# A change to a kernel

A Trainium2 kernel in raw Bass. Each change is traced through the code before it is run; then its result is given, and at the end why.

## The inputs

From the reference program:

~~~python
D_MODEL = 1024
BATCH = 1
SEQ = 256
DEPTH = 2
N_MIXERS = 4
PLE_DIM = 256
ALPHA = (2 * DEPTH) ** 0.25
BETA_INIT = (8 * DEPTH) ** -0.25
LN_EPS = 1e-5
GM_CHUNK = 128
GM_WIDTH = 2 * D_MODEL
GM_GROUPS = 8
FOX_HEADS = 16
FOX_HEAD_DIM = D_MODEL // FOX_HEADS
FOX_BLOCK = 128
GDN_HEADS = 8
GDN_DK = 128
GDN_DV = 128
GDN_CONV = 4
GDN_CHUNK = 64
SSD_INNER = 2 * D_MODEL
SSD_HEAD_DIM = 64
SSD_HEADS = SSD_INNER // SSD_HEAD_DIM
SSD_GROUPS = 4
SSD_STATE = 128
SSD_CONV = 4
SSD_CHUNK = 64
D_FF = 3584
N_EXPERTS = 8
TOP_K = 2
N_LAYERS_PER_MIXER = tuple((DEPTH - m + N_MIXERS - 1) // N_MIXERS for m in range(N_MIXERS))
N_DENSE = (DEPTH + 1) // 2
N_MOE = DEPTH // 2
kernel_name = "hybrid_interleaved_gmlp_fox_gdn_ssd_moe"
~~~

The reference program's inputs, by name, type and shape:

~~~text
x: float32 [1, 256, 1024]
p: float32 [2, 1, 256, 256]
ln_g: float32 [2, 2, 1024]
ln_b: float32 [2, 2, 1024]
gm_w_in: float32 [1, 1024, 4096]
gm_b_in: float32 [1, 4096]
gm_ln_g: float32 [1, 2048]
gm_ln_b: float32 [1, 2048]
gm_w_s: float32 [1, 8, 128, 128]
gm_b_s: float32 [1, 8, 128]
gm_w_out: float32 [1, 2048, 1024]
fox_w_in: float32 [1, 1024, 3088]
fox_b_f: float32 [1, 16]
fox_w_out: float32 [1, 1024, 1024]
gdn_w_in: float32 [0, 1024, 4112]
gdn_conv_w: float32 [0, 4, 3072]
gdn_a_log: float32 [0, 8]
gdn_dt_bias: float32 [0, 8]
gdn_norm_g: float32 [0, 128]
gdn_w_out: float32 [0, 1024, 1024]
ssd_w_in: float32 [0, 1024, 5152]
ssd_conv_w: float32 [0, 4, 3072]
ssd_conv_b: float32 [0, 3072]
ssd_dt_bias: float32 [0, 32]
ssd_a_log: float32 [0, 32]
ssd_d: float32 [0, 32]
ssd_norm_g: float32 [0, 2048]
ssd_w_out: float32 [0, 2048, 1024]
ffn_w_gate: float32 [1, 1024, 3584]
ffn_w_up: float32 [1, 1024, 3584]
ffn_w_down: float32 [1, 3584, 1024]
moe_w_router: float32 [1, 1024, 8]
moe_w_gate: float32 [1, 8, 1024, 3584]
moe_w_up: float32 [1, 8, 1024, 3584]
moe_w_down: float32 [1, 8, 3584, 1024]
ple_w_gate: float32 [2, 1024, 1024]
ple_b_gate: float32 [2, 1024]
ple_w_proj: float32 [2, 256, 1024]
~~~

## The kernel

This version passes the check below. Parts that the changes do not touch are left out, as marked.

~~~python
from contextlib import ExitStack
import concourse.bass as bass
from concourse import mybir
F32 = mybir.dt.float32
F32R = mybir.dt.float32r
BF16 = mybir.dt.bfloat16
I32 = mybir.dt.int32
ALU = mybir.AluOpType
ACT = mybir.ActivationFunctionType
AX = mybir.AxisListType.X
P = 128
W = 512
RAW = 6
SPL = 3
RING = 16
PANEL = 1792
CAP = 96
G3 = 32
FEW = 2
CUT = 64
LN_EPS = 1e-5
def build_trunk(nc, x, p, ln_g, ln_b, gm_w_in, gm_b_in, gm_ln_g, gm_ln_b, gm_w_s, gm_b_s, gm_w_out,
                fox_w_in, fox_b_f, fox_w_out, ffn_w_gate, ffn_w_up, ffn_w_down,
                moe_w_router, moe_w_gate, moe_w_up, moe_w_down, ple_w_gate, ple_b_gate, ple_w_proj, out):
    _, S, D = x.shape
    DEPTH = p.shape[0]
    PD = p.shape[3]
    T = S // P
    KD = D // P
    GW = gm_w_out.shape[1]
    GG = gm_w_s.shape[1]
    GC = GW // GG
    H = fox_b_f.shape[1]
    DH = D // H
    FA = DH + 2
    F = ffn_w_down.shape[1]
    NE = moe_w_router.shape[2]
# ... lines 38 to 42 left out
    N_GIN = 2 * GW // W
# ... lines 44 to 53 left out
    NPAN = F // PANEL
    QTR = PANEL // 4
    CH = PANEL // P
    SLOT = PANEL
    X_BLK = 24
    N_RING = NE * NPAN * X_BLK
    CYC = N_RING // RING
    ROUNDS = -(-S // CAP)
    NQ = CAP * 4
    assert N_RING % RING == 0 and F % PANEL == 0 and QTR == CH * G3 and RING * SLOT == (RAW + 2 * SPL + 2) * 4 * W
    assert ROUNDS * CAP >= S and CAP == 3 * G3
    BIG = NE - FEW
    assert CUT == 2 * G3
    def cut_to(e):
        return CUT if e >= BIG else CAP
# ... lines 69 to 95 stand in the diff
        return (6, 7) if narrow(b) else (6, 7, 0)
# ... lines 97 to 99 left out
    GATE_BANKS = (2, 3, 5, 4)
# ... lines 101 to 103 left out
    ROWS = BIG * CAP + FEW * CUT
# ... lines 105 to 109 left out
    cursor = [base]
    def at(name, shape, dt, offset=None):
        size = 4
        for n in shape[1:]:
            size *= n
        if offset is None:
            offset = cursor[0]
            cursor[0] += (size + 31) // 32 * 32
        return nc.alloc_sbuf_tensor_at(name, shape, dt, offset=offset), offset + (size + 31) // 32 * 32
# ... lines 119 to 122 left out
    ring, _ = at("ring", [P, RING, SLOT], F32, ring_at)
    raw_at = cursor[0]
    raw = keep("raw", [P, RAW, 4, W])
# ... lines 126 to 131 stand in the diff
    par_b = keep("par_b", [P, 4, D])
    xl, _ = at("xl", [P, T, D], F32R, par_b_at)
    par_a = cursor[0]
    b_in, end_a = at("b_in", [P, 2 * GW], F32)
    ln0, _ = at("ln0", [P, 4, D], F32, par_a)
    oth, nxt = at("oth", [P, KD // 2, S], F32R, par_a)
    otl, nxt = at("otl", [P, KD // 2, S], F32R, nxt)
    pn1, nxt = at("pn1", [P, T, PD], F32, nxt)
    pth1, nxt = at("pth1", [P, PD // P, S], F32R, nxt)
# ... lines 141 to 147 stand in the diff
    nxt = max(nxt, e_nxt)
# ... lines 149 to 155 stand in the diff
    iota_at = cursor[0]
    iota_i = keep("iota_i", [P, P], I32)
    iota = keep("iota", [P, P])
# ... lines 159 to 161 left out
    upper_b, nxt = at("upper_b", [P, P], BF16, mask_at)
    ones_b, _ = at("ones_b", [P, P], BF16, mask_at + 2 * P)
# ... lines 164 to 204 left out
    slots_e, w_nxt = at("slots_e", [P, T, NE], F32, w_nxt)
# ... lines 206 to 215 left out
    slots = keep("slots", [P, T, ROUNDS * NE])
# ... lines 217 to 226 left out
    u, nxt = at("u", [P, T, GW], F32, ph)
    v, nxt = at("v", [P, T, GW], F32, nxt)
    ws_raw, _ = at("ws_raw", [P, GG, P], F32, ph)
    ws_t, end = at("ws_t", [P, GG, P], F32, nxt)
    acc, nxt = at("acc", [P, T, D], F32, ph)
    xh, _ = at("xh", [P, T, D], F32R, ph)
    bth, nxt = at("bth", [P, 4, S], F32R, nxt)
    btl, nxt = at("btl", [P, 4, S], F32R, nxt)
    ptl1, _ = at("ptl1", [P, PD // P, S], F32R, nxt + 4 * W)
    sg, nxt = at("sg", [P, T, W], F32, nxt)
    hb, nxt = at("hb", [P, T, W], F32, nxt)
    per_layer = nxt
    spare, _ = at("spare", [P, 2, 4, W], F32R, ph + 4 * T * D)
    assert ph + 4 * T * D + 4 * 8 * W == per_layer
    end = max(end, nxt)
    xt, nxt = at("xt", [P, 2, KD, NQ], F32, ph + 4 * T * D)
    rows_in, _ = at("rows_in", [P, 3, D], F32, ph + 4 * T * D)
# ... lines 244 to 248 left out
    pn0, nxt = at("pn0", [P, T, PD], F32, per_layer)
    pth, nxt = at("pth", [P, PD // P, S], F32R, nxt)
    ptl, nxt = at("ptl", [P, PD // P, S], F32R, nxt)
    turned_hb, _ = at("turned_hb", [P, 4, S], F32, nxt)
    bth2, half_pp = at("bth2", [P, 4, S], F32R, nxt)
    btl2, _ = at("btl2", [P, 4, S], F32R, half_pp)
    pp0, nxt = at("pp0", [P, T, D], F32, nxt)
    end = max(end, nxt)
    sig = acc
    q_nat, nxt = at("q_nat", [P, T, H, FA], F32, ph)
    k_nat, nxt = at("k_nat", [P, T, H, FA], F32, nxt)
    v_nat, nxt = at("v_nat", [P, T, D], F32, nxt)
    qk_t, nxt = at("qk_t", [P, 2, 2 * S], F32, nxt)
    prob, nxt = at("prob", [P, 3, 3 * P], F32, nxt)
    prob_t, nxt = at("prob_t", [P, 2, 3 * P], F32, nxt)
# ... lines 264 to 268 left out
    ps = [nc.alloc_psum_tensor(f"ps{i}", [P, W], F32) for i in range(8)]
# ... lines 270 to 272 left out
    raw_landed2 = [sem(f"raw_landed2_{i}") for i in range(4)]
    streams = [dict(hi=sem(f"hi_split{i}"), lo=sem(f"lo_split{i}"), used=sem(f"used{i}"),
                    tp=sem(f"tp_filled{i}"), tp_hi=sem(f"tp_hi{i}"), tp_lo=sem(f"tp_lo{i}"),
                    var=sem(f"ln_var{i}"), std=sem(f"ln_std{i}"), h=sem(f"h_ready{i}"),
                    gb=sem(f"gate_biased{i}"), gs=sem(f"gate_sigmoid{i}"))
               for i in range(2)]
# ... lines 279 to 346 left out
    xh_ready = sem("xh_ready")
    xl_ready = sem("xl_ready")
# ... lines 349 to 351 left out
    every_ready = sem("every_ready")
    gx_full = sem("gx_full")
    gx_act = sem("gx_act")
    gx_dve = sem("gx_dve")
# ... lines 356 to 369 left out
    last_gate = sem("last_gate")
    proj_copied = sem("proj_copied")
# ... lines 372 to 385 left out
    NB = NE * NPAN
# ... lines 387 to 404 left out
    block = whole.enter_context(nc.Block())
# ... lines 406 to 416 left out
        for i, nb in enumerate(GIN_ORDER):
# ... lines 418 to 433 left out
        def block_loads(first, g0, gate, up, j, skip=0):
# ... lines 435 to 441 left out
        def swiglu_loads(first, g0, gate, up, down, headed=False):
# ... lines 443 to 454 left out
        for nb in range(2):
            for half in range(2):
                load(cols(ple_w_gate[0], nb * W, half))
        for nb in range(N_FIN):
# ... lines 459 to 526 left out
    def _(pool):
        step = [0]
# ... lines 529 to 576 left out
        def norms(dst, layer, s):
            for n in range(2):
                bcast(dst[:, 2 * n, :], ln_g[layer, n], s)
                bcast(dst[:, 2 * n + 1, :], ln_b[layer, n], s)
        pool.wait_ge(gm_biased, 2 * N_GIN)
# ... lines 582 to 591 stand in the diff
        pool.dma_start(pn1[:, :, :], p[1, 0].rearrange("(m p) n -> p m n", p=P)).then_inc(pn_landed[1], 16)
# ... lines 593 to 597 left out
        def gather_rows(first, rows):
            for i in range(2 * T):
                if i == 3:
                    pool.wait_ge(rows_added, first + 1)
# ... lines 602 to 609 left out
        with pool.If(pool.value_load(cnt_i[0:1, 0:1], min_val=0, max_val=S + CAP - CUT) > CAP):
            pool.wait_ge(rows_ready, 2)
# ... lines 612 to 619 stand in the diff
        def round_hi(g, times=1):
            slot, ss = g % RAW, g % SPL
            act.wait_ge(raw_landed[slot], 16 * (g // RAW + 1))
            if g >= SPL:
                act.wait_ge(s0["used"], g - SPL + 1)
            nc.scalar.copy(split[:, ss, 0], raw[:, slot]).then_inc(s0["hi"], times)
        def gate_hi(n):
            act.wait_ge(raw_landed2[n], 16)
# ... lines 628 to 634 left out
        def tp_hi(dst, n=W, which=0):
            st = streams[which]
# ... lines 637 to 640 left out
        def stream_t(dst, q, m):
            return dst[:, 4 * q:4 * q + 4, m * P:(m + 1) * P]
        def ln_sqrt(k, which=0, m=slice(None)):
            act.wait_ge(streams[which]["var"], k)
            nc.scalar.activation(std[:, m], var[:, m], ACT.Sqrt).then_inc(streams[which]["std"], 1)
        def stream_hi(which=0):
# ... lines 647 to 649 left out
        def norm_sqrt(k, m, which=0):
            ln_sqrt((0 if which else 1 + (k - 1) * T) + m + 1, which, slice(m, m + 1))
        def tile_hi(m, which=0):
            for q in range(2):
                tp_hi(stream_t(hth, q, m), W, which)
# ... lines 655 to 742 left out
        def ple(g0, ready, last):
            st = streams[0]
            for nb in range(2):
# ... lines 746 to 749 left out
                for m in range(T):
                    act.wait_ge(st["gb"], nb * T + m + 1)
                    part = sig[:, m, nb * W:(nb + 1) * W]
# ... lines 753 to 758 stand in the diff
                for nb in range(2):
                    pieces = 2 if nb == 1 and m == T - 1 else 1
                    for i in range(pieces):
                        act.wait_ge(st["gb"], 2 * m + nb + i + 1)
                        part = sig[:, m, nb * W + i * (W // pieces):nb * W + (i + 1) * (W // pieces)]
                        nc.scalar.activation(part, part, ACT.Sigmoid).then_inc(st["gs"], 1)
# ... lines 765 to 773 left out
        def small_out(times, bank, n, tok=slice(0, S)):
# ... lines 775 to 780 left out
        def fin_out(i):
            act.wait_ge(s0["used"], G_FIN + 2 * i + 2)
            what, half = FIN_COLS[i] // 2, FIN_COLS[i] % 2
            for m in range(T):
                bank = ps[((i + 1) % 2 * 2 if i < 3 else 0) + m]
                if what < 2:
                    dst = (q_nat, k_nat)[what][:, m, half * (H // 2):(half + 1) * (H // 2), 0:DH]
# ... lines 788 to 850 left out
        nc.scalar.copy(xh[:, 0, :], h[:, 0, :]).then_inc(xh_ready, 1)
        tile_hi(1)
        act.wait_ge(s0["h"], H_NORM3 + 2 * T)
# ... lines 854 to 868 stand in the diff
        def store(e, ready, reuse, copied, row):
            b = FINISHED.index(e) % 2
# ... lines 871 to 873 left out
            if e >= BIG:
                nc.scalar.copy(y_out[:, b, 0:W], ps[5][:, :]).then_inc(y_copied, 2)
# ... lines 876 to 880 left out
            nc.scalar.copy(y_out[:, b, 0:W], ps[2][:, :]).then_inc(y_copied, 1)
            nc.scalar.copy(y_out[:, b, W:W + 2 * P], ps[3][:, 0:2 * P]).then_inc(y_copied, 1)
            act.wait_ge(y_copied, copied)
            act.dma_start(table[bass.ds(row, CAP), 0:3 * 2 * P], y_out[0:CAP, b, :]).then_inc(y_stored[b], 16)
            act.dma_start(table[bass.ds(row, CAP), 3 * 2 * P:D].rearrange("(g p) n -> p g n", g=3),
# ... lines 886 to 892 stand in the diff
                if b or r is not None:
                    act.wait_ge(bt_ready, hid0 + b)
                banks = gate_banks(b)
# ... lines 896 to 905 stand in the diff
                    done = ORDER[b - 1][0]
                    n = FINISHED.index(done)
                    store(done, used0 + (G_MOE + down_at(b - 1) + 8),
                          None if r is None and n < 2 else store0 + 32 * (n // 2),
                          copy0 + 2 * (n + 1), row0 + (1 + first_row(done)))
# ... lines 911 to 917 stand in the diff
        most = act.value_load(cnt_i[0:1, 0:1], min_val=0, max_val=S + CAP - CUT)
        experts(None, range(NB - 1))
        with act.If(most > CAP):
            experts(None, [NB - 1])
            act.wait_ge(rows_added, 2 * T)
            with act.Fori(1, ROUNDS) as r:
                store(NE - 1, act.snap(G_MOE + r * N_RING), act.snap(r * (32 * NE // 2) - 32), act.snap(r * (2 * NE)),
                      act.snap(r * ROWS - (CUT - 1)))
                for b in range(2):
# ... lines 927 to 933 stand in the diff
            for m in range(T):
                nc.scalar.mul(acc[:, m, :], h[:, m, :], ALPHA).then_inc(acc_init, 1)
        with act.If(most <= CAP):
# ... lines 937 to 950 stand in the diff
        s0 = streams[0]
        step = [0, 0]
        def seq(ins, which=0):
            s = (dve_step, dve_step2)[which]
            step[which] += 1
            ins.then_inc(s, 1)
            dve.wait_ge(s, step[which])
        def rest_lo(g, times=1):
            slot, ss = g % RAW, g % SPL
# ... lines 960 to 967 left out
        def tp_lo(dst, hi, n=W, which=0):
            st = streams[which]
# ... lines 970 to 974 left out
        def stream_t(dst, q, m):
            return dst[:, 4 * q:4 * q + 4, m * P:(m + 1) * P]
        def stream_lo(q, m, which=0):
            tp_lo(stream_t(htl, q, m), stream_t(hth, q, m), W, which)
        def ln_var(n_stats, which=0):
# ... lines 980 to 983 left out
        def ln_rstd(k, which=0, m=slice(None)):
# ... lines 985 to 990 left out
        def centre(t, m, part, gain, which=0):
# ... lines 992 to 996 left out
        def acc_stats(m, half, which=0):
# ... lines 998 to 1006 stand in the diff
# ... lines 1007 to 1014 left out
                nc.vector.tensor_scalar(var[:, m:m + 1], mv[:, m, 1:2], LN_EPS, None, ALU.add)\
                    .then_inc(streams[which]["var"], 1)
                if m == T - 1 and meanwhile is not None:
                    meanwhile(1)
                for half in range(2):
                    part = slice(half * W, (half + 1) * W)
                    seq(centre(acc, m, part, par[:, 2 * n, part]), which)
# ... lines 1022 to 1029 stand in the diff
                    dve.wait_ge(s0["used"], g_end)
# ... lines 1031 to 1198 left out
        def ple(g0, pp, last):
            st = streams[0]
            for nb in range(2):
# ... lines 1202 to 1206 left out
                dve.wait_ge(st["used"], g0 + 2 + 2 * nb)
                for m in range(T):
                    nc.vector.tensor_tensor(sig[:, m, part], ps[2 * (1 - nb) + m][:, :], ple_b[:, 0, part], ALU.add)\
                        .then_inc(st["gb"], 1)
                for m in range(T):
                    dve.wait_ge(st["gs"], nb * T + m + 1)
                    seq(nc.vector.tensor_tensor(sig[:, m, part], sig[:, m, part], pp[:, m, part], ALU.mult))
                    nc.vector.tensor_tensor(h[:, m, part], h[:, m, part], sig[:, m, part], ALU.add)\
# ... lines 1215 to 1224 stand in the diff
                    for i in range(pieces):
                        part = slice(nb * W + i * n, nb * W + (i + 1) * n)
                        nc.vector.tensor_tensor(sig[:, m, part], ps[GATE_BANKS[2 * m + nb]][:, i * n:(i + 1) * n],
                                                ple_b[:, 1, part], ALU.add).then_inc(st["gb"], 1)
                    for i in range(pieces):
                        part = slice(nb * W + i * n, nb * W + (i + 1) * n)
                        dve.wait_ge(st["gs"], 2 * m + nb + i + 1)
                        seq(nc.vector.tensor_tensor(sig[:, m, part], sig[:, m, part], pp1[:, m, part], ALU.mult), 1)
                        nc.vector.tensor_tensor(h[:, m, part], h[:, m, part], sig[:, m, part], ALU.add)\
                            .then_inc(st["h"], 1)
        def gate_rest(i):
            rest_lo(G_PLE + 1 + i)
# ... lines 1237 to 1318 left out
        def select(e):
# ... lines 1320 to 1337 stand in the diff
                .then_inc(xl_ready, 1)
# ... lines 1339 to 1351 left out
        def wide(t):
            return t.rearrange("p (m a) -> p m a", a=1).broadcast_to([P, T, NE])
        seq(nc.vector.tensor_tensor(member[:, :, :], eqk[:, :, :], wide(two8[:, :, 1]), ALU.is_ge))
        nc.vector.tensor_tensor(gap[:, :], top8[:, :, 1], top8[:, :, 0], ALU.subtract).then_inc(gap_ready, 1)
# ... lines 1356 to 1362 stand in the diff
        def square(t, of_row):
# ... lines 1364 to 1370 left out
        def by_place(dst, src):
            for m in range(T):
# ... lines 1373 to 1378 stand in the diff
            nc.vector.tensor_copy(expert_i[:, :], expert_f[:, :]).then_inc(placed, 1)
# ... lines 1380 to 1407 left out
        def rows_to_gather():
            for e in range(NE):
# ... lines 1410 to 1425 stand in the diff
                                                  op0=ALU.mult, op1=ALU.add)
# ... lines 1427 to 1433 left out
                                           in1=acc[:, m, :], op0=ALU.mult, op1=ALU.add).then_inc(rows_added, 1)
# ... lines 1435 to 1441 stand in the diff
                for q, bank in enumerate(banks):
                    last = q == len(banks) - 1
                    dve.wait_ge(e_silu, silu0 + (3 * b + (3 if last else q + 1)))
                    ins = nc.vector.tensor_tensor(m_sg[:, q, :], ps[bank][:, 0:QTR], m_sg[:, q, :], ALU.mult)
                    if last:
                        ins.then_inc(e_hid, 1)
# ... lines 1448 to 1451 left out
            def turn_hidden(b):
                dve.wait_ge(e_hid, hid0 + (b + 1))
                if 0 < b < NB - 1:
                    dve.wait_ge(s0["used"], used0 + (G_MOE + down_at(b - 1) + 8))
# ... lines 1456 to 1461 left out
                last.then_inc(bt_ready, 1)
# ... lines 1463 to 1471 stand in the diff
                        dve.wait_ge(st_full, full0)
                    select(slice(e, e + 1) if r is None else bass.ds(dve.snap(r * NE + e), 1))
# ... lines 1474 to 1481 stand in the diff
        dve.wait_ge(route_ready, 1)
        most = dve.value_load(cnt_i[0:1, 0:1], min_val=0, max_val=S + CAP - CUT)
        experts(None, range(NB - 1))
        with dve.If(most > CAP):
            experts(None, [NB - 1])
# ... lines 1487 to 1495 stand in the diff
            for r in range(1, ROUNDS):
                for a, z in ((0, BIG), (BIG, NE)):
# ... lines 1498 to 1519 left out
    def _(pe):
        s0 = streams[0]
        def mm(o, a, b, start, stop):
            return nc.tensor.matmul(o, a, b, start=start, stop=stop)
# ... lines 1524 to 1529 left out
        def turn(srcs, which=0):
# ... lines 1531 to 1538 left out
        def turned(which=0):
# ... lines 1540 to 1542 left out
        def cols_granules(g, banks, st=s0, g_of=None, fresh=None, between=None):
# ... lines 1544 to 1556 left out
        def cols_by_tile(g, banks, fresh, between=None):
# ... lines 1558 to 1572 left out
        def rows_granule(g, ah, al, k0, first, final, banks=(0, 1, 2, 3)):
# ... lines 1574 to 1611 left out
        def keep_busy(bank, n, wide=False):
            a, b = (ident, ident) if wide else (ident_b, ones_b)
            for _ in range(n):
                mm(ps[bank][:, 0:P], a[:, :], b[:, :], True, True)
# ... lines 1616 to 1672 left out
        def turn_half(q, which=0):
# ... lines 1674 to 1677 left out
        def turn_tile(m, which=0, between=None):
            for q in range(2):
                n_h[0] += 1
                if q and between is not None:
                    between()
                pe.wait_ge(streams[which]["h"], n_h[0])
                turn(quarter(h, m, q), which)
# ... lines 1685 to 1687 left out
        def down(gv, gs, n0, between=None):
# ... lines 1689 to 1709 left out
        def dense_block(j, gj, between=None):
# ... lines 1711 to 1723 left out
        for m in range(T):
            pe.wait_ge(s0["tp_lo"], nt[0] - T + m + 1)
            tok = slice(m * P, (m + 1) * P)
            for i in range(2):
# ... lines 1728 to 1730 left out
                for kk in range(2):
                    if i:
                        pe.wait_ge(s0["lo"] if kk else down_lo, gd + 1 if kk else 1)
# ... lines 1734 to 1739 left out
        def ple(g0, fresh, between):
# ... lines 1741 to 1764 stand in the diff
        rows_granule(G_PLE, pth, ptl, 0, True, True, banks=(4, 5, 0, 1))
# ... lines 1766 to 1768 left out
        def small(bank, n, wsh, wsl, fresh, tiles=range(T)):
            for m in tiles:
                tok = slice(m * P, (m + 1) * P)
# ... lines 1772 to 1779 left out
        def small_turn(bank, n, times, tiles=range(T)):
# ... lines 1781 to 1930 left out
        pe.wait_ge(proj_copied, 3 * T)
        small(4, NE, wrh, wrl, fresh, (1,))
        small_turn(5, NE, 3, (1,)).then_inc(lg_full, 1)
        keep_busy(7, 26)
        pe.wait_ge(mem_ready, T)
# ... lines 1936 to 1974 stand in the diff
            def gate_up(b):
                e = ORDER[b][0]
                for which, banks in enumerate((gate_banks(b), up_banks(b))):
                    for k in range(KD):
                        slot = landed(gu_at(b) + which * KD + k)
                        for q, bank in enumerate(banks):
                            if which == 1 and k == 0 and bank in gate_banks(b):
                                pe.wait_ge(e_silu, silu0 + (3 * b + gate_banks(b).index(bank) + 1))
                            for t in range(4):
                                if narrow(b):
# ... lines 1985 to 1992 stand in the diff
                pe.wait_ge(bt_ready, hid0 + (b + 1))
                j = ORDER[b][1]
                bt = m_bt_last if b == NB - 1 else m_bt
                got = 0
                first = down_at(b) % RING
                for c in range(CH):
# ... lines 1999 to 2007 left out
                    else:
                        for t, q, n in PIECES:
                            grp, n0 = (t, q) if t < 3 else (q, 3)
# ... lines 2011 to 2016 left out
            def select_turn():
                pe.wait_ge(sel_ready, sel0 + 1)
                for m in range(T):
                    last = nc.tensor.transpose(ps[4][0:CAP, m * P:(m + 1) * P], sel[:, m, :], ident[:, :])
                last.then_inc(st_full, 1)
# ... lines 2022 to 2038 stand in the diff
                    e, j = ORDER[b - 1]
                    if j == 0 and e not in (0, BIG):
                        pe.wait_ge(y_copied, copy0 + 2 * (FINISHED.index(e - 1) + 1))
# ... lines 2042 to 2044 left out
        def last_stage(sel_done):
            for m in range(T):
                for half in range(2):
                    if m == 0:
                        pe.wait_ge((last_low, last_high)[half], 1)
                        pe.wait_ge(st_copied, sel_done)
# ... lines 2051 to 2061 stand in the diff
        with pe.If(most <= CAP):
            last_stage(1)
# ... lines 2064 to 2070 stand in the diff
_INS = ["x", "p", "ln_g", "ln_b", "gm_w_in", "gm_b_in", "gm_ln_g", "gm_ln_b", "gm_w_s", "gm_b_s", "gm_w_out",
        "fox_w_in", "fox_b_f", "fox_w_out", "ffn_w_gate", "ffn_w_up", "ffn_w_down",
        "moe_w_router", "moe_w_gate", "moe_w_up", "moe_w_down", "ple_w_gate", "ple_b_gate", "ple_w_proj"]
def kernel(**inputs):
# ... lines 2075 to 2080 left out
    for name in _INS:
        a = _np.ascontiguousarray(inputs[name])
        arrays[f"in_{name}_dram"] = a
        args.append(nc.dram_tensor(f"in_{name}_dram", a.shape, _mybir.dt.from_np(a.dtype), kind="ExternalInput").ap())
    shape = _np.shape(inputs["x"])
    args.append(nc.dram_tensor("out_dram", shape, _mybir.dt.float32, kind="ExternalOutput").ap())
# ... lines 2087 to 2089 left out
~~~

## The check

Each version is built for the chip and then run in the instruction-level simulator with its race detector on. The run must end, and the outputs must be finite and agree with the reference within bounds. A version can fail by a data race, a semaphore race, a deadlock, NaN or inf, wrong values, a read of memory that it has not written, or a refusal by the build. The simulator fills memory that was never written with NaN and refuses most reads of bytes that still belong to an earlier tile.

## Change 1, to the kernel above

~~~diff
--- before.py
+++ after.py
@@ -69,27 +69,22 @@
     def first_row(e):
         return e * CAP if e < BIG else BIG * CAP + (e - BIG) * CUT
     def block_order():
-        wide = [(e, j) for e in range(1, BIG) for j in range(NPAN)]
-        few = [(e, j) for e in range(BIG, NE) for j in range(NPAN)]
-        between = len(few) - NPAN
-        order = [(0, j) for j in range(NPAN)]
-        for i, block in enumerate(wide):
-            order.append(block)
-            for k in range(between):
-                if (k + 1) * len(wide) // (between + 1) == i + 1:
-                    order.append(few[k])
-        return order + few[between:]
+        order = [(e, j) for e in range(BIG) for j in range(NPAN)]
+        order.insert(1, (BIG, 0))
+        order.insert(6, (BIG, 1))
+        return order + [(NE - 1, j) for j in range(NPAN)]
     ORDER = block_order()
     FINISHED = [e for e, j in ORDER if j == NPAN - 1]
-    assert len(ORDER) == NE * NPAN and FINISHED[-1] == NE - 1
+    assert FEW == 2 and NPAN == 2 and len(ORDER) == NE * NPAN and FINISHED[-1] == NE - 1
     def narrow(b):
         return ORDER[b][0] >= BIG
     def block_before(b):
         same = [a for a in range(b) if narrow(a) == narrow(b)]
         return same[-1] if same else None
-    FIRST_BANKS = (3, 5)
-    REST_BANKS = (2, 3, 5)
-    NGX = 2 + 2 * KD
+    GX_BANK = (0, 1, 4, 6, 7, 0, 1, 4, 3, 5, 2, 3, 5, 2, 3, 5)
+    XT_AT = (0, 2, 3, 4, 5, 6, 1, 7)
+    EXPERTS_AT = (((0, 0, 1), (1, BIG, 1), (2, 1, 2)), ((0, 3, 3), (3, NE - 1, 1)))
+    HALF_1 = 1
     def gate_banks(b):
         return (0, 1) if narrow(b) else (0, 1, 4)
     def up_banks(b):
@@ -126,6 +121,7 @@
     split = keep("split", [P, SPL, 2, 4, W], F32R)
     split1, _ = at("split1", [P, SPL + 1, 2, 4, W], F32R, raw_at + (RAW - 2) * 4 * 4 * W)
     hth_at = cursor[0]
+    ht, _ = at("ht", [P, KD, S], F32, hth_at)
     hth = keep("hth", [P, KD, S], F32R)
     htl = keep("htl", [P, KD, S], F32R)
     par_b_at = cursor[0]
@@ -141,7 +137,7 @@
     assert nxt <= end_a
     pp1, nxt = at("pp1", [P, T, D], F32, par_a)
     zeros, nxt = at("zeros", [P, W // 2], F32, nxt)
-    every, e_nxt = at("every", [P, T, NE, CAP], F32R, nxt)
+    every0, e_nxt = at("every0", [P, T, 4, CAP], F32R, nxt)
     sel, nxt = at("sel", [P, T, CAP], F32, nxt)
     sel_t, nxt = at("sel_t", [P, S], F32, nxt)
     m_bt, nxt = at("m_bt", [P, 3, CH, G3], F32, nxt)
@@ -149,7 +145,11 @@
     assert nxt <= end_a
     y_out, _ = at("y_out", [P, 2, 3 * 2 * P], F32, par_b_at)
     table = nc.dram_tensor("expert_rows", (TABLE + 1, D), F32)
+    ple_b_at = cursor[0]
     ple_b = keep("ple_b", [P, DEPTH, D])
+    every1, e_nxt = at("every1", [P, T, 4, CAP], F32R, ple_b_at)
+    assert e_nxt <= ple_b_at + 4 * D
+    every = (every0, every1)
     ident = keep("ident", [P, P])
     upper = keep("upper", [P, P])
     ones = keep("ones", [P, P])
@@ -582,10 +582,6 @@
         norms(ln0, 0, ln0_landed)
         pool.wait_ge(mixed, 2 * T * 2)
         norms(par_b, 1, ln1_landed)
-        def gate_rest(n):
-            pool.wait_ge(streams[1]["hi"], n + 1)
-            pool.tensor_tensor(split1[:, n, 1], raw[:, n], split1[:, n, 0].bitcast(F32), ALU.subtract)\
-                .then_inc(streams[1]["lo"], 1)
         pool.wait_ge(streams[0]["used"], G_FFN)
         pool.dma_start(pn0[:, :, :], p[0, 0].rearrange("(m p) n -> p m n", p=P)).then_inc(pn_landed[0], 16)
         pool.wait_ge(streams[0]["h"], 4 * T)
@@ -612,8 +608,6 @@
             for b in range(2):
                 pool.wait_ge(y_stored[b], 32 * (4 * ROUNDS - b))
             gather_rows(2 * T, 1 + TABLE - CUT)
-        for n in range(4):
-            gate_rest(n)
     @block.scalar
     def _(act):
         s0 = streams[0]
@@ -753,6 +747,11 @@
                     nc.scalar.activation(part, part, ACT.Sigmoid).then_inc(st["gs"], 1)
                 for m in range(T):
                     tp_hi(stream_t(hth, nb, m))
+        def last_tile(m, dst):
+            for q in range(2):
+                act.wait_ge(streams[1]["tp"], 2 * m + q + 1)
+                nc.scalar.copy(stream_t(dst, q, m), ps[6 + q][:, :].rearrange("p (c t) -> p c t", t=P))\
+                    .then_inc(streams[1]["tp_hi"], 1)
         def last_ple():
             st = streams[1]
             for m in range(T):
@@ -854,15 +853,11 @@
         nc.scalar.copy(xh[:, 1, :], h[:, 1, :]).then_inc(xh_ready, 1)
         small_out(3, 4, NE, slice(P, S))
         projected(G_PROJ, pp1, (4, 5, 0, 1), range(T, 2 * T))
-        def first_gathered(done):
-            act.wait_ge(gx_full, done * NGX + 1)
-            nc.scalar.copy(xt[:, 0, 0:4, 0:CAP], ps[FIRST_BANKS[0]][:, 0:4 * CAP].rearrange("p (k s) -> p k s", k=4))\
-                .then_inc(gx_act, 1)
-        def rest_gathered(full):
-            for n in range(0, 2 * KD, 2):
-                c0 = 0 if n // KD else CAP
-                act.wait_ge(gx_full, full + (2 + n + 1))
-                nc.scalar.copy(xt[:, n // KD, n % KD, c0:NQ], ps[REST_BANKS[n % 3]][:, 0:NQ - c0]).then_inc(gx_act, 1)
+        def gathered(half, full):
+            for k in range(0, KD, 2):
+                n = half * KD + k
+                act.wait_ge(gx_full, full + n + 1)
+                nc.scalar.copy(xt[:, half, k, :], ps[GX_BANK[n]][:, 0:NQ]).then_inc(gx_act, 1)
         def unfold_last():
             act.wait_ge(s0["used"], USED_MOE)
             nc.scalar.copy(y_last[0:CUT, 0:W], ps[5][0:CUT, :]).then_inc(last_low, 1)
@@ -886,7 +881,7 @@
                           y_out[CAP:P, b, :].rearrange("p (g n) -> p g n", g=3)).then_inc(y_stored[b], 16)
         def experts(r, blocks=range(NB)):
             used0, full0, store0, copy0, row0, hid0, gx0 = [0 if r is None else act.snap(r * n)
-                                                            for n in (N_RING, 1, 32 * NE // 2, 2 * NE, ROWS, NB, NGX)]
+                                                            for n in (N_RING, 1, 32 * NE // 2, 2 * NE, ROWS, NB, 2 * KD)]
             for b in blocks:
                 e, j = ORDER[b]
                 act.wait_ge(s0["used"], used0 + (G_MOE + gu_at(b) + KD))
@@ -896,10 +891,10 @@
                 for q, bank in enumerate(banks):
                     nc.scalar.activation(m_sg[:, q, :], ps[bank][:, 0:QTR], ACT.Silu)\
                         .then_inc(e_silu, 4 - len(banks) if q == len(banks) - 1 else 1)
-                if b == 0:
-                    rest_gathered(gx0)
-                if b == 0 and r is None:
-                    act.wait_ge(gx_full, NGX)
+                if b == HALF_1:
+                    gathered(1, gx0)
+                if b == HALF_1 and r is None:
+                    act.wait_ge(gx_full, 2 * KD)
                     for m in range(T):
                         nc.scalar.mul(acc[:, m, :], h[:, m, :], ALPHA).then_inc(acc_init, 1)
                 if b and ORDER[b - 1][1] == NPAN - 1:
@@ -911,7 +906,7 @@
                 if (e, j) == (NE - 1, SEL_J + 1):
                     act.wait_ge(st_full, full0 + 1)
                     nc.scalar.copy(sel_t[0:CUT, :], ps[4][0:CUT, 0:S]).then_inc(st_copied, 1)
-        first_gathered(0)
+        gathered(0, 0)
         act.wait_ge(gap_ready, 1)
         nc.scalar.activation(gap[:, :], gap[:, :], ACT.Exp).then_inc(gap_exp, 1)
         act.wait_ge(route_ready, 1)
@@ -927,7 +922,7 @@
                     act.wait_ge(y_stored[b], act.snap(r * (32 * NE // 2)))
                 for m in range(T):
                     nc.scalar.copy(xh[:, m, :], h[:, m, :]).then_inc(xh_ready, 1)
-                first_gathered(r)
+                gathered(0, act.snap(r * (2 * KD)))
                 experts(r)
             act.wait_ge(s0["used"], USED_ALL)
             act.wait_ge(rows_added, 2 * T)
@@ -937,14 +932,14 @@
             experts(None, [NB - 1])
         nc.scalar.activation(std[:, 0:1], var[:, 0:1], ACT.Sqrt)
         unfold_last()
+        norm_sqrt(1, 0, 1)
         gate_hi(0)
-        norm_sqrt(1, 0, 1)
         gate_hi(1)
+        last_tile(0, ht)
+        norm_sqrt(1, 1, 1)
         gate_hi(2)
-        tile_hi(0, 1)
-        norm_sqrt(1, 1, 1)
+        last_tile(1, hth)
         gate_hi(3)
-        tile_hi(1, 1)
         last_ple()
     @block.vector
     def _(dve):
@@ -998,9 +993,6 @@
             seq(nc.vector.bn_stats(stats[:, m, half, :], acc[:, m, half * W:(half + 1) * W]), which)
         def norm(k, total, par, n, which=0, meanwhile=None):
             for m in range(T):
-                if m > 0 and which == 1:
-                    stream_lo(0, m - 1, which)
-                    stream_lo(1, m - 1, which)
                 total(m, 0)
                 if m > 0 and which == 0:
                     stream_lo(0, m - 1, which)
@@ -1022,8 +1014,9 @@
                     if half == 0:
                         ln_rstd((0 if which else 1 + (k - 1) * T) + m + 1, which, slice(m, m + 1))
                     scale_bias(h, acc, m, part, par[:, 2 * n + 1, part]).then_inc(streams[which]["h"], 1)
-            for q in range(2):
-                stream_lo(q, T - 1, which)
+            if which == 0:
+                for q in range(2):
+                    stream_lo(q, T - 1, which)
         def residual(k, g_end):
             def total(m, half):
                 if m == T - 1 and half == 1:
@@ -1215,10 +1208,22 @@
                         .then_inc(st["h"], 1)
                 for m in range(T):
                     stream_lo(nb, m)
+        def gate_lo(n):
+            dve.wait_ge(streams[1]["hi"], n + 1)
+            nc.vector.tensor_tensor(split1[:, n, 1], raw[:, n], split1[:, n, 0].bitcast(F32), ALU.subtract)\
+                .then_inc(streams[1]["lo"], 1)
         def last_ple():
             st = streams[1]
+            gate_lo(0)
+            for q in range(2):
+                dve.wait_ge(st["tp_hi"], T + q + 1)
+                nc.vector.tensor_tensor(stream_t(htl, q, 1), ps[6 + q][:, :].rearrange("p (c t) -> p c t", t=P),
+                                        stream_t(hth, q, 1).bitcast(F32), ALU.subtract).then_inc(st["tp_lo"], 1)
             for m in range(T):
                 for nb in range(2):
+                    if m == 0:
+                        for n in (1,) if nb == 0 else (2, 3):
+                            gate_lo(n)
                     pieces = 2 if nb == 1 and m == T - 1 else 1
                     n = W // pieces
                     dve.wait_ge(last_gate, 2 * m + nb + 1)
@@ -1320,18 +1325,13 @@
             for m in range(T):
                 ins = nc.vector.tensor_scalar(sel[:, m, :], iota[:, 0:CAP], slots[:, m, e], None, ALU.is_equal)
             ins.then_inc(sel_ready, 1)
-        def select_first(slot):
-            for m in range(T):
-                ins = nc.vector.tensor_scalar(every[:, m, 0, :], iota[:, 0:CAP], slot(m), None, ALU.is_equal)
-            ins.then_inc(every_ready, 1)
-        def select_rest(at_e):
-            for half, first in ((0, 1), (1, 4)):
-                n = 4 * half + 4 - first
+        def select_half(half, at_e):
+            for a, e, n in EXPERTS_AT[half]:
                 for m in range(T):
                     ramp = iota[:, 0:CAP].rearrange("p (a s) -> p a s", a=1).broadcast_to([P, n, CAP])
-                    slot = slots[:, m, at_e(first, n)].rearrange("p (e a) -> p e a", a=1).broadcast_to([P, n, CAP])
-                    ins = nc.vector.tensor_tensor(every[:, m, first:first + n, :], ramp, slot, ALU.is_equal)
-                ins.then_inc(every_ready, 1)
+                    slot = slots[:, m, at_e(e, n)].rearrange("p (e a) -> p e a", a=1).broadcast_to([P, n, CAP])
+                    ins = nc.vector.tensor_tensor(every[half][:, m, a:a + n, :], ramp, slot, ALU.is_equal)
+            ins.then_inc(every_ready, 1)
         def rest_x(first, m):
             dve.wait_ge(xh_ready, first + (m + 1))
             nc.vector.tensor_tensor(xl[:, m, :], h[:, m, :], xh[:, m, :].bitcast(F32), ALU.subtract)\
@@ -1356,7 +1356,6 @@
         dve.wait_ge(rank_full, 1)
         ranks = ps[2][:, 0:T * NE].rearrange("p (m e) -> p m e", e=NE)
         seq(nc.vector.tensor_tensor(slots_e[:, :, :], member[:, :, :], ranks, ALU.mult))
-        select_first(lambda m: slots_e[:, m, 0:1])
         loads = ps[2][:, T * NE:(T + 1) * NE]
         seq(nc.vector.scalar_tensor_tensor(out=load_key[:, :], in0=loads, scalar=16.0, in1=tie[:, :],
                                            op0=ALU.mult, op1=ALU.add))
@@ -1373,6 +1372,8 @@
                 seq(nc.vector.tensor_tensor(picked[:, m, :, :], perm[:, :, :], square(src[:, m, :], False), ALU.mult))
             seq(nc.vector.tensor_reduce(dst, picked[:, :, :, :], AX, ALU.add))
         by_place(slots[:, :, 0:NE], slots_e)
+        for half in range(2):
+            select_half(half, lambda e, n: slice(e, e + n))
         def route_weights():
             seq(nc.vector.tensor_tensor(above[:, :, :], perm[:, :, :], square(number[:, :], False), ALU.mult))
             seq(nc.vector.tensor_reduce(expert_f[:, :], above[:, :, :], AX, ALU.add))
@@ -1410,16 +1411,11 @@
                 seq(nc.vector.tensor_scalar(row_of[:, :, e], slots[:, :, e], float(first_row(e)), None, ALU.add))
             seq(nc.vector.memset(row_of[:, :, NE - 1], 0.0))
             rows_of_tokens(1 + ROWS - CUT)
-        def first_gathered(done):
-            dve.wait_ge(gx_full, done * NGX + 2)
-            nc.vector.tensor_copy(xt[:, 0, 4:8, 0:CAP], ps[FIRST_BANKS[1]][:, 0:4 * CAP].rearrange("p (k s) -> p k s", k=4))\
-                .then_inc(gx_dve, 1)
-        def rest_gathered(full):
-            for n in range(1, 2 * KD, 2):
-                c0 = 0 if n // KD else CAP
-                dve.wait_ge(gx_full, full + (2 + n + 1))
-                nc.vector.tensor_copy(xt[:, n // KD, n % KD, c0:NQ], ps[REST_BANKS[n % 3]][:, 0:NQ - c0])\
-                    .then_inc(gx_dve, 1)
+        def gathered(half, full):
+            for k in range(1, KD, 2):
+                n = half * KD + k
+                dve.wait_ge(gx_full, full + n + 1)
+                nc.vector.tensor_copy(xt[:, half, k, :], ps[GX_BANK[n]][:, 0:NQ]).then_inc(gx_dve, 1)
         def add_weighted(m, half, bank):
             part = acc[:, m, half * W:(half + 1) * W]
             return nc.vector.scalar_tensor_tensor(out=part, in0=ps[bank][:, :], scalar=wcur[:, m:m + 1], in1=part,
@@ -1435,7 +1431,7 @@
         def weights(e):
             nc.vector.tensor_copy(wcur[:, :], comb[:, :, e])
         def experts(r, blocks=range(NB)):
-            used0, silu0, hid0, full0, gx0 = [0 if r is None else dve.snap(r * n) for n in (N_RING, 3 * NB, NB, 1, NGX)]
+            used0, silu0, hid0, full0, gx0 = [0 if r is None else dve.snap(r * n) for n in (N_RING, 3 * NB, NB, 1, 2 * KD)]
             def hidden(b):
                 dve.wait_ge(s0["used"], used0 + (G_MOE + gu_at(b) + 2 * KD))
                 banks = up_banks(b)
@@ -1463,9 +1459,8 @@
             for b in blocks:
                 e, j = ORDER[b]
                 hidden(b)
-                if b == 0:
-                    rest_gathered(gx0)
-                    dve.wait_ge(gx_full, gx0 + NGX)
+                if b == HALF_1:
+                    gathered(1, gx0)
                 turn_hidden(b)
                 if (e, j) == (NE - 1, SEL_J):
                     if r is not None:
@@ -1474,8 +1469,7 @@
                 if r is None:
                     for i in ADD_AT.get(b, ()):
                         add_rows(i, 0)
-        first_gathered(0)
-        select_rest(lambda e, n: slice(e, e + n))
+        gathered(0, 0)
         route_weights()
         rows_to_gather()
         weights(NE - 1)
@@ -1487,9 +1481,9 @@
             with dve.Fori(1, ROUNDS) as r:
                 for m in range(T):
                     rest_x(dve.snap(r * T), m)
-                select_first(lambda m: slots[:, m, bass.ds(dve.snap(r * NE), 1)])
-                select_rest(lambda e, n: bass.ds(dve.snap(r * NE + e), n))
-                first_gathered(r)
+                for half in range(2):
+                    select_half(half, lambda e, n: bass.ds(dve.snap(r * NE + e), n))
+                gathered(0, dve.snap(r * (2 * KD)))
                 experts(r)
             for e in range(NE):
                 seq(nc.vector.tensor_scalar(row_of[:, :, e], slots[:, :, e], float(first_row(e)), None, ALU.add))
@@ -1741,24 +1735,43 @@
             cols_by_tile(g0, [2, 3], fresh, between)
             pe.wait_ge(proj_copied, 2 * T)
             cols_granules(g0 + 2, [0, 1], between=lambda: turn_half(0))
-        def last_ple(between):
+        def last_turn(m, between=None):
+            for q in range(2):
+                if q and between is not None:
+                    between()
+                pe.wait_ge(streams[1]["h"], 2 * m + q + 1)
+                if m:
+                    pe.wait_ge(streams[1]["tp_hi"], q + 1)
+                for c in range(4):
+                    last = nc.tensor.transpose(ps[6 + q][:, c * P:(c + 1) * P],
+                                               h[:, m, (4 * q + c) * P:(4 * q + c + 1) * P], ident[:, :])
+                last.then_inc(streams[1]["tp"], 1)
+        def last_ple():
             st = streams[1]
-            for m in range(T):
-                tok = slice(m * P, (m + 1) * P)
-                for nb in range(2):
-                    bank = ps[GATE_BANKS[2 * m + nb]]
-                    for k in range(KD):
-                        if nb == 0 and k % 4 == 0:
-                            pe.wait_ge(st["tp_lo"], 2 * m + k // 4 + 1)
-                        if m == 0 and k % 4 == 0:
-                            pe.wait_ge(st["lo"], 2 * nb + k // 4 + 1)
-                        w = split1[:, 2 * nb + k // 4]
-                        mm(bank[:, :], hth[:, k, tok], w[:, 0, k % 4], k == 0, False)
-                        mm(bank[:, :], hth[:, k, tok], w[:, 1, k % 4], False, False)
-                        last = mm(bank[:, :], htl[:, k, tok], w[:, 0, k % 4], False, k == KD - 1)
-                        if m == 0 and nb == 1 and k == 3:
-                            between()
-                    last.then_inc(last_gate, 1)
+            for nb in range(2):
+                bank = ps[GATE_BANKS[nb]]
+                for k in range(KD):
+                    if k % 4 == 0:
+                        if nb == 0:
+                            pe.wait_ge(st["tp_hi"], k // 4 + 1)
+                        pe.wait_ge(raw_landed2[2 * nb + k // 4], 16)
+                    last = mm(bank[:, :], ht[:, k, 0:P], raw[:, 2 * nb + k // 4, k % 4, :], k == 0, k == KD - 1)
+                last.then_inc(last_gate, 1)
+                if nb == 0:
+                    last_turn(1)
+            tok = slice(P, S)
+            for nb in range(2):
+                bank = ps[GATE_BANKS[2 + nb]]
+                for k in range(KD):
+                    if k % 4 == 0:
+                        if nb == 0:
+                            pe.wait_ge(st["tp_lo"], k // 4 + 1)
+                        pe.wait_ge(st["lo"], 2 * nb + k // 4 + 1)
+                    w = split1[:, 2 * nb + k // 4]
+                    mm(bank[:, :], hth[:, k, tok], w[:, 0, k % 4], k == 0, False)
+                    mm(bank[:, :], hth[:, k, tok], w[:, 1, k % 4], False, False)
+                    last = mm(bank[:, :], htl[:, k, tok], w[:, 0, k % 4], False, k == KD - 1)
+                last.then_inc(last_gate, 1)
         fresh = nt[0]
         turn_tile(0)
         pe.wait_ge(part_added, (NJ - 1) * 2 * T + 2)
@@ -1936,39 +1949,26 @@
         prefix(2, NE, member_b, upper_b, ones_b)
         mm(ps[2][:, T * NE:(T + 1) * NE], ones_b[:, :], member_b[:, 0, :], True, False)
         mm(ps[2][:, T * NE:(T + 1) * NE], ones_b[:, :], member_b[:, 1, :], False, True).then_inc(rank_full, 1)
-        def gather_expert_0(x_at, at_e):
-            pe.wait_ge(xh_ready, x_at)
-            pe.wait_ge(xl_ready, x_at)
-            pe.wait_ge(every_ready, at_e)
+        def gather(half, at_e, gx0):
+            pe.wait_ge(every_ready, at_e + half)
             for k in range(KD):
-                o = ps[FIRST_BANKS[k // 4]][:, k % 4 * CAP:(k % 4 + 1) * CAP]
+                n = half * KD + k
+                same = [a for a in range(n) if GX_BANK[a] == GX_BANK[n]]
+                if same:
+                    pe.wait_ge((gx_act, gx_dve)[same[-1] % 2], gx0 + (same[-1] // 2 + 1))
                 for x in (xh, xl):
                     for m in range(T):
-                        last = mm(o, x[:, m, k * P:(k + 1) * P], every[:, m, 0, :], x is xh and m == 0,
+                        one = every[half][:, m, :, :].rearrange("p e s -> p (e s)")
+                        last = mm(ps[GX_BANK[n]][:, 0:NQ], x[:, m, k * P:(k + 1) * P], one, x is xh and m == 0,
                                   x is xl and m == T - 1)
-                if k % 4 == 3:
-                    last.then_inc(gx_full, 1)
-        def gather_rest(at_e, gx0):
-            for n in range(2 * KD):
-                half, k = n // KD, n % KD
-                if k == 0:
-                    pe.wait_ge(every_ready, at_e + (half + 1))
-                if n >= 3:
-                    pe.wait_ge((gx_act, gx_dve)[(n - 3) % 2], gx0 + (2 + (n - 3) // 2))
-                e0 = 4 * half if half else 1
-                o = ps[REST_BANKS[n % 3]][:, 0:(4 * half + 4 - e0) * CAP]
-                for x in (xh, xl):
-                    for m in range(T):
-                        one = every[:, m, e0:4 * half + 4, :].rearrange("p e s -> p (e s)")
-                        last = mm(o, x[:, m, k * P:(k + 1) * P], one, x is xh and m == 0, x is xl and m == T - 1)
                 last.then_inc(gx_full, 1)
         def scatter_last(bank, m, half):
             return mm(ps[bank][:, :], sel_t[0:CUT, m * P:(m + 1) * P], y_last[0:CUT, half * W:(half + 1) * W],
                       True, True)
         def experts(r):
             land0, hid0, copy0, sel0, gx0 = [0 if r is None else pe.snap(r * n)
-                                             for n in (16 * CYC, NB, 2 * NE, 1, 1 + KD)]
-            silu0, at_e = [n if r is None else pe.snap(r * step + n) for step, n in ((3 * NB, 0), (3, 1))]
+                                             for n in (16 * CYC, NB, 2 * NE, 1, KD)]
+            silu0, at_e = [n if r is None else pe.snap(r * step + n) for step, n in ((3 * NB, 0), (2, 1))]
             def landed(n):
                 pe.wait_ge(ring_landed[n % RING], land0 + 16 * (n // RING + 1))
                 return n % RING
@@ -1985,8 +1985,8 @@
                                     grp, quarter = t % 2, t // 2 * 2 + q
                                 else:
                                     grp, quarter = (t, q) if t < 3 else (q, 3)
-                                tok = e % 4 * CAP + grp * G3
-                                last = mm(ps[bank][t * G3:(t + 1) * G3, 0:QTR], xt[:, e // 4, k, tok:tok + G3],
+                                tok = XT_AT[e] % 4 * CAP + grp * G3
+                                last = mm(ps[bank][t * G3:(t + 1) * G3, 0:QTR], xt[:, XT_AT[e] // 4, k, tok:tok + G3],
                                           ring[:, slot, quarter * QTR:(quarter + 1) * QTR], k == 0, k == KD - 1)
                         last.then_inc(s0["used"], 1)
             def down(b):
@@ -2022,17 +2022,17 @@
             for b in range(NB + 1):
                 if b < NB:
                     if b == 0:
-                        pe.wait_ge(gx_act, gx0 + 1)
-                        pe.wait_ge(gx_dve, gx0 + 1)
+                        gather(0, at_e, gx0)
+                        pe.wait_ge(gx_act, gx0 + KD // 2)
+                        pe.wait_ge(gx_dve, gx0 + KD // 2)
                     else:
                         pe.wait_ge(e_hid, hid0 + b)
-                    if b == 1:
-                        pe.wait_ge(gx_act, gx0 + (1 + KD))
-                        pe.wait_ge(gx_dve, gx0 + (1 + KD))
                     gate_up(b)
-                    if b == 0:
+                    if b == HALF_1:
                         pe.wait_ge(route_ready, 1)
-                        gather_rest(at_e, gx0)
+                        gather(1, at_e, gx0)
+                        pe.wait_ge(gx_act, gx0 + KD)
+                        pe.wait_ge(gx_dve, gx0 + KD)
                     if ORDER[b] == (NE - 1, SEL_J + 1):
                         select_turn()
                 if b:
@@ -2051,11 +2051,13 @@
                     scatter_last(LAST_BANKS[2 * m + half], m, half).then_inc(last_full, 1)
             n_h[0] = nt[1] = 0
             keep_busy(7, 60)
-            turn_tile(0, 1, lambda: keep_busy(3, 10))
+            last_turn(0, lambda: keep_busy(3, 10))
             keep_busy(3, 4)
-            last_ple(lambda: turn_tile(1, 1))
+            last_ple()
         keep_busy(7, 20)
-        gather_expert_0(T, 1)
+        pe.wait_ge(proj_copied, 4 * T)
+        pe.wait_ge(xh_ready, T)
+        pe.wait_ge(xl_ready, T)
         experts(None)
         pe.wait_ge(route_ready, 1)
         most = pe.value_load(cnt_i[0:1, 0:1], min_val=0, max_val=S + CAP - CUT)
@@ -2064,7 +2066,8 @@
         with pe.If(most > CAP):
             with pe.Fori(1, ROUNDS) as r:
                 pe.wait_ge(y_copied, pe.snap(r * (2 * NE)))
-                gather_expert_0(pe.snap((r + 1) * T), pe.snap(r * 3 + 1))
+                pe.wait_ge(xh_ready, pe.snap((r + 1) * T))
+                pe.wait_ge(xl_ready, pe.snap((r + 1) * T))
                 experts(r)
             last_stage(ROUNDS)
     whole.close()
~~~

### Trace

1. Hunks in order.
- `block_order` rewritten; `GX_BANK`, `XT_AT`, `EXPERTS_AT`, `HALF_1` replace the old bank tables.
- `ht` is an F32 name on `hth`'s bytes; `every` becomes `every0` (old place) and `every1` (on `ple_b`).
- Pool loses `gate_rest`; DVE gains `gate_lo`.
- ACT: `last_tile`, `gathered`, new order at the tail. DVE: `norm` without `stream_lo` for stream 1, `select_half`, `gathered`.
- PE: `last_turn`, `last_ple`, `gather`, new waits at `b == 0` and `b == HALF_1`, `at_e` step 2, `proj_copied` wait.

2. Block order. The base list has 12 entries. After the inserts: 0:(0,0) 1:(6,0) 2:(0,1) 3:(1,0) 4:(1,1) 5:(2,0) 6:(6,1) 7:(2,1) 8:(3,0) ... 13:(5,1) 14:(7,0) 15:(7,1). That is 16 entries. `FINISHED` = 0,1,6,2,3,4,5,7, so the assert holds. For a first-panel down, PE waits `FINISHED.index(e-1)+1`: e=1 needs `y_copied` 2, e=2 needs 4, e=3 needs 8, e=7 needs 6. For e=3, down(8) runs in PE trip 9, while ACT stores expert 2 in trip 8 after down(7). No cycle. Bank 5 holds expert 6 from down(1) to down(6); expert 7 starts at down(14), behind its copy.

3. Placement. `EXPERTS_AT[0]` puts e0 at 0, e6 at 1, e1 and e2 at 2 and 3; half 1 puts e3..e5 at 0..2 and e7 at 3. `XT_AT` = (0,2,3,4,5,6,1,7) gives the same positions. All four positions of each half are written, so the 384-column operand is fully defined. Blocks 0 and 1 use only half 0. Half 1 is first read at block 8.

4. Bytes of `every`. One half is 2*4*96*4 = 3072 bytes, under the 4096 bytes of `ple_b[:,0]`. Layer 1's bias is `ple_b[:,1]`, untouched. The layer-0 bias is read by DVE in `ple`, and DVE itself later writes `every1`, behind its own `seq` waits, so its order holds. Does `every0` collide? `sel` is placed at the same `nxt`: `sel` 768, `sel_t` 1024, then `m_bt`, whose first 1280 bytes lie under `every0`. `turn_hidden(0)` writes `m_bt` before half 1 is gathered. DVE's `gathered(0, 0)` waits `gx_full >= 8` for n=7, so PE has read all of `every0`. Half 1's selection is still alive then, but lies on `ple_b`. This is exactly the case the split covers.

5. Counts of the gather. n=0..4 use banks 0,1,4,6,7 without a wait; n=5 on bank 0 waits `gx_act` 1; n=6 on bank 1 waits `gx_dve` 1; n=7 on bank 4 waits `gx_act` 2. Half 1: n=8,9,10 use 3,5,2; n=11 waits `gx_act` 5 (n=8 gives the fifth ACT increment); n=12 waits `gx_dve` 5; n=13 `gx_act` 6; n=14 `gx_dve` 6; n=15 `gx_act` 7. All match. Per round: 8 each, 16 on `gx_full`, 2 on `every_ready`; the snaps use KD, 2*KD and 2.

6. Are the banks free? `proj_copied >= 4*T` covers ACT's projection copies of 0 and 1, which follow the small copy of bank 4. Banks 6 and 7 fed the transposes whose results the router matmuls needed before `mem_ready`. Bank 2 was read by DVE for `ranks`; half 1 keeps `route_ready` before it. The Trainium skill says in its PSUM page that two engines on one bank and quadrant at once raise a collision, so evacuation matters: PE waits `gx_act` and `gx_dve` for 4 before `gate_up(0)` and for 8 before down(0), which writes 2 and 3.

7. Deadlock around `HALF_1`. PE: gather 0, gate_up(0), gate_up(1), gather 1, down(0). DVE: hidden(0), turn_hidden(0), hidden(1), gathered(1), turn_hidden(1), which waits for down(0). ACT: silu 1, gathered(1). PE's down(0) needs `bt_ready` 1, already given. Closed. The removed DVE wait on `NGX` is met by n=15, which waits `gx_full` 16. ACT overwrites `xh` through `acc` only after `gx_full >= 16`. `y_out` over `xl` is written after down(2).

8. Dynamic weights for block 1. The ring loads of (6,0) must follow `placed`. DVE gives it in `route_weights`, after `gathered(0,0)`, which needs only gather 0. The load loop is left out; nothing printed shows it fixing block 1 to expert 0.

9. `rows_in` is 12288 bytes, exactly `xt` half 0. Half 0 is finished with at block 7 and row gathers wait for stored rows; the exact waits are left out. Whole half 0 is now written before block 0: over `ptl1` at 10240..12288, read by PE's projection, earlier in PE's order than the gather.

10. Tail. PE `last_turn(0)` gives `tp` 1,2 after `h` 1,2. ACT `last_tile(0, ht)` gives `tp_hi` 1,2. PE tile 0 reads `ht[:, k, 0:P]` after these, and `raw` after its own `raw_landed2` wait. `last_turn(1)` waits `h` 3,4 and `tp_hi` 1,2 before overwriting 6 and 7. ACT then gives `tp_hi` 3,4; DVE waits T+q+1 = 3,4 and gives `tp_lo` 1,2; PE tile 1 waits those. `ht` and `hth` use disjoint token columns. Both operands of tile 0 are F32, of tile 1 F32R.

11. Could the tail stall? ACT's `norm_sqrt(1,1,1)` stands after `last_tile(0)`, which needs only `h` 1,2; DVE issues those before tile 1's `var`. `last_turn(1)` needs std 2, given before `last_tile(1)`. DVE `gate_lo(0)` needs `hi` 1. `gate_lo(2)` and `(3)` need `hi` 4, which follows `last_tile(1)`; PE's tile 0 does not need `lo`. No ring of waits. `lo` now rises 1..4 from one engine, and PE waits 2*nb + k//4 + 1 as before.

12. Ring overlap: `split1`, `hth` and `htl` lie over ring bytes. ACT writes them after `unfold_last`'s `USED_MOE` wait; DVE writes only after `hi` or `tp_hi`. `split1` begins at raw slot 4, so raw slots 0..3 stay intact for PE's direct reads.

13. Weighing. No fault is found in the printed lines. The riskiest new access is `m_bt` over `every0` while half 1's selection lives, closed by DVE's wait for `gx_full` 8 and by `every1` on `ple_b`. What remains is the unseen load loop and `ADD_AT` under the new order. The forecast is a pass.

Verdict before the run: it passes the check (chance of passing: 79 in 100).

### Result

The version passed the check. It also gave the right result on a Trainium2 chip.

## Why change 1 passed

A near version failed with a data race:

~~~text
PsumBankConflict: PSUM bank conflict (core 0): PE WRITE(ps0) and the earlier Activation READ(ps0) both use PSUM bank 0, partitions 0-31, and nothing orders them: the earlier instruction is Activation instruction #254 and engine PE is only synchronized with Activation instructions through #253.
Prior Instruction I-5864 : ACT TensorCopy wait:S[used0]>=88 out=[dt.float32@pp1_65_set+1024:[[2048, 128], [1, 512]]] in=[dt.float32@ps0_set:[[512, 128], [1, 512]]]  update:S[proj_copied]++1
[cut]
~~~

From that version to this one:

~~~diff
--- before.py
+++ after.py
@@ -1460,7 +1460,7 @@
                 e, j = ORDER[b]
                 hidden(b)
-                turn_hidden(b)
                 if b == HALF_1:
                     gathered(1, gx0)
+                turn_hidden(b)
                 if (e, j) == (NE - 1, SEL_J):
                     if r is not None:
@@ -2028,11 +2028,10 @@
                     else:
                         pe.wait_ge(e_hid, hid0 + b)
-                    if b == HALF_1 + 1:
-                        pe.wait_ge(gx_act, gx0 + KD)
-                        pe.wait_ge(gx_dve, gx0 + KD)
                     gate_up(b)
                     if b == HALF_1:
                         pe.wait_ge(route_ready, 1)
                         gather(1, at_e, gx0)
+                        pe.wait_ge(gx_act, gx0 + KD)
+                        pe.wait_ge(gx_dve, gx0 + KD)
                     if ORDER[b] == (NE - 1, SEL_J + 1):
                         select_turn()
@@ -2057,4 +2056,5 @@
             last_ple()
         keep_busy(7, 20)
+        pe.wait_ge(proj_copied, 4 * T)
         pe.wait_ge(xh_ready, T)
         pe.wait_ge(xl_ready, T)
~~~

The easiest break was the first gather. It now starts in `ps[0]` and `ps[1]` (`GX_BANK` begins 0, 1), and PE writes them before any `gx_act` wait, while ACT's `projected(G_PROJ, pp1, (4, 5, 0, 1), range(T, 2 * T))` may still be reading those banks.

The added `pe.wait_ge(proj_copied, 4 * T)`, 8 with T = 2, orders the gather after all projection copies. Without it, the last printed PE wait on `proj_copied` is for 3 * T = 6.

The near version lacked that line. Its message names a PE write of `ps0` against the ACT TensorCopy from `ps0` into `pp1` that increments `proj_copied`, with PE synchronized only through Activation #253 and the copy being #254. With banks (4, 5, 0, 1), bank 0 is the third copy of the second group, likely the seventh increment, so 6 does not cover it.

The kernel before the change was safe: expert 0 was gathered into `FIRST_BANKS = (3, 5)`, and the first printed PE write of banks 0 and 1 after the projection is in `gate_up(0)`, behind `gx_act`, which ACT raised after its projection copies.

The rule is in the message and in the Trainium skill's PSUM page: two engines on one bank and quadrant at once collide, reads included. The near version on a chip: not run.

The trace in hindsight. The forecast was right. Step 6 decided it: `proj_copied >= 4*T` covers ACT's reads of banks 0 and 1, and the near version's message names the read of bank 0. Step 5's bank and semaphore counts recount correctly.

Step 11 is false in "`gate_lo(2)` and `(3)` need `hi` 4, which follows `last_tile(1)`": `gate_lo(n)` waits n + 1, so `gate_lo(2)` needs 3, raised by `gate_hi(2)` before `last_tile(1)`. Only `gate_lo(3)` needs 4. The wait chain still closes.

Step 6's account of banks 6 and 7, step 8's load loop, step 9's row gathers and step 12's ring base rest on left-out lines. The pass settles the open doubts in steps 8, 9 and 13 for the tested input.

To carry over. When a change moves a matmul's first output to other PSUM banks, find the last engine read of each new bank and check that a PE wait before the write covers that read, because the new banks may have been ordered only through a later wait.
